# A change to a kernel

A Trainium2 kernel in Tile for eight cores. Each change is traced through the code before it is run; then its result is given, and at the end why.

## The inputs

From the reference program:

~~~python
D_MODEL = 1024
BATCH = 1
SEQ = 512
DEPTH = 2
D_FF = 2816
MLSTM_HEADS = 4
MLSTM_HEAD_DIM = 64
MLSTM_WIDTH = MLSTM_HEADS * MLSTM_HEAD_DIM
MLSTM_CHUNK = 64
SSM_HEADS = 8
SSM_HEAD_DIM = 64
SSM_WIDTH = SSM_HEADS * SSM_HEAD_DIM
SSM_STATE = 128
SSM_GROUPS = 2
SSM_CONV = 4
SSM_CONV_DIM = SSM_WIDTH + 2 * SSM_GROUPS * SSM_STATE
SSM_CHUNK = 128
DIFF_HEADS = 4
DIFF_QK_DIM = 32
DIFF_V_DIM = 64
DIFF_WIDTH = DIFF_HEADS * DIFF_V_DIM
Q_BLOCK = 128
REL_BUCKETS = 32
REL_MAX_DIST = 128
D_MIX = MLSTM_WIDTH + SSM_WIDTH + DIFF_WIDTH
IN_SPLIT_SIZES = (MLSTM_WIDTH, MLSTM_WIDTH, MLSTM_WIDTH, MLSTM_WIDTH, MLSTM_HEADS, MLSTM_HEADS,
                  SSM_WIDTH, SSM_CONV_DIM, SSM_HEADS,
                  2 * DIFF_HEADS * DIFF_QK_DIM, 2 * DIFF_HEADS * DIFF_QK_DIM, DIFF_WIDTH)
D_IN = sum(IN_SPLIT_SIZES)
NORM_EPS = 1e-6
kernel_name = 'hymba_style_mlstm_ssd_diffattn_macaron'
~~~

The reference program's inputs, by name, type and shape, before any split over the cores:

~~~text
x: bfloat16 [1, 512, 1024]
ffn1_norm_w: bfloat16 [2, 1024]
ffn1_w_gate: bfloat16 [2, 1024, 2816]
ffn1_w_up: bfloat16 [2, 1024, 2816]
ffn1_w_down: bfloat16 [2, 2816, 1024]
mix_norm_w: bfloat16 [2, 1024]
w_in: bfloat16 [2, 1024, 3344]
mlstm_gate_bias: bfloat16 [2, 2, 4]
mlstm_norm_w: bfloat16 [2, 256]
ssm_conv_w: bfloat16 [2, 4, 1024]
ssm_conv_b: bfloat16 [2, 1024]
ssm_dt_bias: bfloat16 [2, 8]
ssm_A_log: bfloat16 [2, 8]
ssm_D: bfloat16 [2, 8]
ssm_norm_w: bfloat16 [2, 512]
diff_q_norm_w: bfloat16 [2, 2, 32]
diff_k_norm_w: bfloat16 [2, 2, 32]
diff_lambda: bfloat16 [2, 4, 32]
diff_subln_w: bfloat16 [2, 64]
rel_bias: bfloat16 [32, 4]
w_out: bfloat16 [2, 1024, 1024]
ffn2_norm_w: bfloat16 [2, 1024]
ffn2_w_gate: bfloat16 [2, 1024, 2816]
ffn2_w_up: bfloat16 [2, 1024, 2816]
ffn2_w_down: bfloat16 [2, 2816, 1024]
~~~

## The kernel

This version passes the check below.

~~~python
import contextlib
import math
import ml_dtypes
import numpy as np
import concourse.bass as bass
from concourse import mybir
BF = mybir.dt.bfloat16
F32 = mybir.dt.float32
ACTF = mybir.ActivationFunctionType
OP = mybir.AluOpType
AX = mybir.AxisListType
ALL = ("core_a", "core_b", "hbm")
P = 128
NB = 4
NG = 2
nb = NB // NG
TT = nb * P
NK = 8
FF = 352
EPS = 1e-6
GROUPS = [list(range(8))]
def input_shard_spec():
    col3 = (None, None, ALL)
    return {
        "x": col3,
        "ffn1_w_gate": col3, "ffn1_w_up": col3, "ffn1_w_down": (None, ALL, None),
        "ffn2_w_gate": col3, "ffn2_w_up": col3, "ffn2_w_down": (None, ALL, None),
        "w_out": col3,
        "ffn1_norm_w": (None, ALL), "ffn2_norm_w": (None, ALL), "mix_norm_w": (None, ALL),
    }
def _t5_bucket(n):
    n = np.maximum(n, 0)
    nf = np.maximum(n, 1).astype(np.float32)
    large = 16 + (np.log(nf / np.float32(16)) / np.float32(math.log(128 / 16)) * np.float32(16)).astype(np.int32)
    large = np.minimum(large, 31)
    return np.where(n < 16, n, large)
def _consts():
    i = np.arange(P)
    ident = np.eye(P, dtype=np.float32)
    triu = (i[:, None] <= i[None, :]).astype(np.float32)
    lows = (i[:, None] > i[None, :]).astype(np.float32)
    ones = np.ones((P, P), np.float32)
    e127 = np.zeros((P, P), np.float32)
    e127[127, :] = 1
    cf = np.concatenate([ident, triu, lows, ones, e127], axis=1)
    neg = np.float32(-1e30)
    mask_st = np.where(i[:, None] > i[None, :], neg, 0).astype(np.float32)
    mask_ts = np.where(i[None, :] > i[:, None], neg, 0).astype(np.float32)
    flip = ident[::-1].copy()
    cb = np.concatenate([ident, flip, mask_st, mask_ts, ones], axis=1).astype(ml_dtypes.bfloat16)
    rel = 511 - np.arange(640)
    bk = _t5_bucket(rel)
    oh = np.zeros((64, 640), np.float32)
    for j, (r, b) in enumerate(zip(rel, bk)):
        if r >= 0:
            oh[b, j] = 1
        else:
            oh[32, j] = neg
    oh = oh.astype(ml_dtypes.bfloat16)
    sel = np.zeros((8, 10), np.float32)
    for c in range(8):
        sel[c, 0 if c < 4 else 1] = 1
        sel[c, 2 + 4 * (c // 4): 6 + 4 * (c // 4)] = 1
    return cf, cb, oh, sel
def kernel(tc, ins, outs):
    nc = tc.nc
    out = outs[0]
    cf_np, cb_np, oh_np, sel_np = _consts()
    cf_d = nc.inline_tensor(cf_np, name="constf")
    cb_d = nc.inline_tensor(cb_np, name="constb")
    oh_d = nc.inline_tensor(oh_np, name="conoh")
    sel_d = nc.inline_tensor(sel_np, name="consel")
    strip_d = nc.dram_tensor("strip_scratch", [1, 640], BF)
    V, S, T, G = nc.vector, nc.scalar, nc.tensor, nc.gpsimd
    SYNC = mybir.DependencyInfo(mybir.DependencyClass.Sync, mybir.DependencyReason.DATA)
    with contextlib.ExitStack() as es:
        wp = es.enter_context(tc.sbuf_pool(name="wp", bufs=1))
        cp = es.enter_context(tc.sbuf_pool(name="cp", bufs=1))
        wk = es.enter_context(tc.sbuf_pool(name="wk", bufs=2))
        pm = es.enter_context(tc.psum_pool(name="pm", bufs=8))
        def big(shape, name):
            return pm.tile(shape, F32, name=name, tag="big")
        def small(shape, dt, name):
            return pm.tile(shape, dt, name=name, tag="big")
        def work(shape, dt, name, bufs=2):
            return wk.tile(shape, dt, name=name, tag=name, bufs=bufs)
        c = nc.sync.partition_id()
        h = c % 4
        g2 = c // 4
        dma = nc.sync.dma_start
        cb = cp.tile([P, 5 * P], BF, name="cb")
        x0 = cp.tile([P, NB, P], BF, name="x0")
        nw_b = cp.tile([P, 3, 2], BF, name="nw_b")
        nwf = cp.tile([P, 6], F32, name="nwf")
        cf = cp.tile([P, 5 * P], F32, name="cf")
        identb = cb[:, 0:P]
        flipb = cb[:, P:2 * P]
        mask_st = cb[:, 2 * P:3 * P]
        mask_ts = cb[:, 3 * P:4 * P]
        onesb = cb[:, 4 * P:5 * P]
        identf = cf[:, 0:P]
        triu = cf[:, P:2 * P]
        lows = cf[:, 2 * P:3 * P]
        onesf = cf[:, 3 * P:4 * P]
        e127 = cf[:, 4 * P:5 * P]
        selt = cp.tile([P, 10], F32, name="selt")
        cwc = cp.tile([P, 3, 8], BF, name="cwc")
        cbr = cp.tile([1, 3, 2, P], BF, name="cbr")
        gbi = cp.tile([P, 2, 2], BF, name="gbi")
        dtb = cp.tile([P, 2], BF, name="dtb")
        alg = cp.tile([P, 2], BF, name="alg")
        dsk = cp.tile([P, 2], BF, name="dsk")
        lamt = cp.tile([P, 2, 4, 32], BF, name="lamt")
        qkw = cp.tile([64, 2, 2], BF, name="qkw")
        wyb = cp.tile([P, 2, 2], BF, name="wyb")
        rbt = cp.tile([64, 1], BF, name="rbt")
        oht = cp.tile([64, 640], BF, name="oht")
        W = {}
        def items_ffn(nm, l):
            wgu = wp.tile([P, NK, 2 * FF], BF, name=f"wgu_{nm}_{l}", tag="wgu", bufs=3)
            wd = wp.tile([P, 3, 1024], BF, name=f"wd_{nm}_{l}", tag="wd", bufs=3)
            W[nm, l] = (wgu, wd)
            wg = ins[nm + "_w_gate"][l].rearrange("(k p) n -> p k n", p=P)
            wu = ins[nm + "_w_up"][l].rearrange("(k p) n -> p k n", p=P)
            hk = NK // 2
            it = []
            for q in range(2):
                ks = slice(q * hk, (q + 1) * hk)
                it.append((wgu[:, ks, 0:FF], wg[:, ks, :]))
                it.append((wgu[:, ks, FF:2 * FF], wu[:, ks, :]))
            dn = ins[nm + "_w_down"][l]
            it.append((wd[:, 0:2, :], dn[0:256, :].rearrange("(j p) n -> p j n", p=P)))
            it.append((wd[0:96, 2, :], dn[256:352, :]))
            return it
        def items_mix(l):
            wa = wp.tile([P, NK, 512], BF, name=f"wa_{l}", tag="wa", bufs=1)
            wx = wp.tile([P, NK, 320], BF, name=f"wx_{l}", tag="wx", bufs=1)
            wgt = wp.tile([P, NK, 4], BF, name=f"wgt_{l}")
            wo = wp.tile([P, 8, P], BF, name=f"wo_{l}")
            W["m", l] = (wa, wx, wgt, wo)
            wi = ins["w_in"][l].rearrange("(k p) n -> p k n", p=P)
            it = []
            it.append((wx[:, :, 0:128], wi[:, :, bass.ds(2056 + g2 * 128, 128)]))
            it.append((wx[:, :, 128:256], wi[:, :, bass.ds(2312 + g2 * 128, 128)]))
            it.append((wx[:, :, 256:320], wi[:, :, bass.ds(1544 + c * 64, 64)]))
            for j, o in enumerate([1024 + h, 2568 + c, 1028 + h]):
                it.append((wgt[:, :, j:j + 1], wi[:, :, bass.ds(o, 1)]))
            offs = [2576 + h * 64, 2832 + h * 64, h * 64, 256 + h * 64, 512 + h * 64, 3088 + h * 64,
                    768 + h * 64, 1032 + c * 64]
            for j, o in enumerate(offs):
                it.append((wa[:, :, j * 64:(j + 1) * 64], wi[:, :, bass.ds(o, 64)]))
            wod = ins["w_out"][l]
            it.append((wo[0:64, 0:4, :], wod[0:256].rearrange("(r q) n -> q r n", q=64)))
            it.append((wo[0:64, 4:8, :], wod[768:1024].rearrange("(r q) n -> q r n", q=64)))
            it.append((wo[64:128, :, :], wod[256:768].rearrange("(r q) n -> q r n", q=64)))
            return it
        def items_small():
            it = [(selt[:], sel_d[bass.ds(c, 1), :].partition_broadcast(P))]
            cw = ins["ssm_conv_w"].rearrange("l k f -> f (l k)")
            cbv = ins["ssm_conv_b"]
            for i, (o, n) in enumerate([(512 + g2 * 128, 128), (768 + g2 * 128, 128), (c * 64, 64)]):
                it.append((cwc[0:n, i, :], cw[bass.ds(o, n), :]))
                it.append((cbr[:, i, :, 0:n], cbv[:, bass.ds(o, n)].unsqueeze(0)))
            gb = ins["mlstm_gate_bias"].rearrange("l a f -> (l a) f")
            it.append((gbi[:].rearrange("p l a -> p (l a)").unsqueeze(2), gb[:, bass.ds(h, 1)].partition_broadcast(P)))
            for t, nm in [(dtb, "ssm_dt_bias"), (alg, "ssm_A_log"), (dsk, "ssm_D")]:
                it.append((t[:].unsqueeze(2), ins[nm][:, bass.ds(c, 1)].partition_broadcast(P)))
            it.append((lamt[:].rearrange("p l a d -> p (l a d)"),
                       ins["diff_lambda"].rearrange("l a d -> (l a d)").unsqueeze(0).partition_broadcast(P)))
            it.append((qkw[:, 0, :], ins["diff_q_norm_w"].rearrange("l a b -> (a b) l")))
            it.append((qkw[:, 1, :], ins["diff_k_norm_w"].rearrange("l a b -> (a b) l")))
            it.append((wyb[0:64, 0, :], ins["mlstm_norm_w"][:, bass.ds(h * 64, 64)].rearrange("l f -> f l")))
            it.append((wyb[0:64, 1, :], ins["diff_subln_w"].rearrange("l f -> f l")))
            it.append((wyb[64:128, 0, :], ins["ssm_norm_w"][:, bass.ds(c * 64, 64)].rearrange("l f -> f l")))
            it.append((rbt[0:32, :], ins["rel_bias"][:, bass.ds(h, 1)]))
            it.append((oht[:], oh_d[:, :]))
            return it
        paced = []
        def issue(item, after=None):
            with nc.allow_non_contiguous_dma("parameter columns"):
                i = dma(out=item[0], in_=item[1])
            if after is not None:
                tc.add_manual_dep(i.ins, after.ins.name, SYNC, reason="pace the weight loads")
        def event(inst):
            if paced:
                for item in paced.pop(0)():
                    issue(item, inst)
        nwi = [(nw_b[:, j, :], ins[nm].rearrange("l f -> f l"))
               for j, nm in enumerate(["ffn1_norm_w", "mix_norm_w", "ffn2_norm_w"])]
        for it in [(x0[:], ins["x"][0].rearrange("(b p) f -> p b f", p=P)), (cb[:], cb_d[:, :])] + nwi:
            issue(it)
        first = items_ffn("ffn1", 0)
        for it in first[0:4]:
            issue(it)
        G.memset(cwc[64:128, 2, :], 0.0)
        G.memset(rbt[32:64, :], 1.0)
        mh = cp.tile([P, 8], F32, name="mh")
        G.memset(mh[:], -0.5)
        V.tensor_copy(nwf[:], nw_b[:].rearrange("p a l -> p (a l)"))
        resid = cp.tile([P, NB, P], F32, name="resid")
        dg = [cp.tile([P, 8, P], BF, name=f"dg{b}") for b in range(NB)]
        xgf = [cp.tile([P, 8, TT // 2 + nb], F32, name=f"xg{g}") for g in range(NG)]
        xg = [t[:].bitcast(BF) for t in xgf]
        yg = [cp.tile([P, 8, TT], BF, name=f"yg{g}") for g in range(NG)]
        sg = [cp.tile([P, 8, nb], F32, name=f"sg{g}") for g in range(NG)]
        xbc = cp.tile([P, 3, 3 + 512], BF, name="xbc")
        kdT = cp.tile([64, 512], BF, name="kdT")
        tmv = cp.tile([P, NB, 4, 65], BF, name="tmv")
        G.memset(xbc[:, :, 0:3], 0.0)
        for b in range(NB):
            G.memset(tmv[:, b, 2, 64:65], 1.0)
        nsem = 60
        shared = [t[:] for t in dg + xgf + yg + sg]
        cc = es.enter_context(tc.collective(replica_groups=GROUPS, shared_outs=shared, sems=nsem))
        semi = [0]
        def exchange(dst, src, **pat):
            sem = cc.sems[semi[0]]
            semi[0] += 1
            inc = cc.remote_dma_broadcast_einops(dst, src, remote_sem=sem, **pat)
            cc.wait_inc(sem, inc, acquire=[dst])
        def gather(dst, src):
            exchange(dst, src, repeat="R p f -> S p R f")
        prep = {}
        def prepare_shared():
            lp = small([1, 512], F32, "lp")
            line = cp.tile([1, 640], BF, name="line")
            T.matmul(lp[:], lhsT=rbt[:], rhs=oht[:, 0:512], start=True, stop=True)
            S.copy(line[:, 0:512], lp[:])
            lp2 = small([1, 128], F32, "lp2")
            T.matmul(lp2[:], lhsT=rbt[:], rhs=oht[:, 512:640], start=True, stop=True)
            S.copy(line[:, 512:640], lp2[:])
            dma(out=strip_d[:, :], in_=line[:])
            strip = cp.tile([P, 512], BF, name="strip")
            src = strip_d[0:1, 0:512]
            dma(out=strip[:], in_=bass.AP(src.tensor, src.offset, [[1, P], [1, 512]]))
            prep["strip"] = strip
            cw5 = cp.tile([P, 3, 8], BF, name="cw5")
            V.tensor_scalar(cw5[:], cwc[:], 0.5, None, OP.mult)
            V.tensor_scalar(cbr[:, 0:2], cbr[:, 0:2], 0.5, None, OP.mult)
            V.tensor_scalar(cbr[:, 2, :, 0:64], cbr[:, 2, :, 0:64], 0.5, None, OP.mult)
            lamp = cp.tile([P, 2, 2, 32], F32, name="lamp")
            for l in range(2):
                lam4 = lamt[:, l].rearrange("p (a b) d -> p a b d", a=2)
                V.tensor_tensor(lamp[:, l], lam4[:, :, 0, :], lam4[:, :, 1, :], OP.mult)
            ls = cp.tile([P, 2, 2], F32, name="ls")
            V.tensor_reduce(ls[:], lamp[:], AX.X, OP.add)
            S.activation(ls[:], ls[:], ACTF.Exp)
            nlam = cp.tile([P, 2], F32, name="nlam")
            an = cp.tile([P, 2, nb, 2], F32, name="an")
            G.memset(an[:], -1.0)
            sgn = cp.tile([P, nb, 2], F32, name="sgn")
            G.memset(sgn[:], -1.0)
            G.memset(sgn[:, :, 0:1], 1.0)
            ea = cp.tile([P, 2], F32, name="eal")
            S.activation(ea[:], alg[:], ACTF.Exp)
            bias3 = cp.tile([P, 2, nb, 3], F32, name="bias3")
            dskf = cp.tile([P, 2], F32, name="dskf")
            V.tensor_copy(dskf[:], dsk[:])
            qkf = cp.tile([64, 2, 2], F32, name="qkf")
            V.tensor_scalar(qkf[:, 0, :], qkw[:, 0, :], 32 ** -0.5, None, OP.mult)
            V.tensor_copy(qkf[:, 1, :], qkw[:, 1, :])
            wy = cp.tile([P, 2, 2], F32, name="wy")
            V.tensor_copy(wy[64:128, 0, :], wyb[64:128, 0, :])
            for l in range(2):
                lam_init = 0.8 - 0.6 * math.exp(-0.3 * l)
                V.scalar_tensor_tensor(nlam[:, l:l + 1], ls[:, l, 1:2], -lam_init, ls[:, l, 0:1], OP.add, OP.subtract)
                for j in range(nb):
                    V.tensor_scalar(an[:, l, j, 0:1], ea[:, l:l + 1], -1.0, None, OP.mult)
                    V.tensor_copy(bias3[:, l, j, 0:1], gbi[:, l, 0:1])
                    V.tensor_copy(bias3[:, l, j, 1:2], dtb[:, l:l + 1])
                    V.tensor_copy(bias3[:, l, j, 2:3], gbi[:, l, 1:2])
                V.tensor_tensor(wy[0:64, 0, l:l + 1], wyb[0:64, 0, l:l + 1], selt[0:64, 0:1], OP.mult)
                V.scalar_tensor_tensor(wy[0:64, 1, l:l + 1], wyb[0:64, 1, l:l + 1], 1.0 - lam_init, selt[0:64, 1:2], OP.mult, OP.mult)
                diag = cp.tile([P, 3, 4, P], BF, name=f"diag{l}", tag="diag", bufs=2)
                for i in range(3):
                    V.tensor_tensor(diag[:, i], identb.unsqueeze(1).to_broadcast([P, 4, P]),
                                    cw5[:, i, 4 * l:4 * l + 4].unsqueeze(2).to_broadcast([P, 4, P]), OP.mult)
                prep[l] = dict(an=an[:, l], bias3=bias3[:, l], dsk=dskf[:, l:l + 1], nlam=nlam[:, l:l + 1],
                               wq=qkf[:, 0, l:l + 1], wk=qkf[:, 1, l:l + 1], diag=diag,
                               wyo=wy[0:64, 0, l:l + 1], wyd=wy[0:64, 1, l:l + 1], wys=wy[64:128, 0, l:l + 1])
            prep["sgn"] = sgn
        def rpow(dst, src, scale, n, name):
            t = wk.tile([P, n], F32, name=name + "_ms", tag=f"rp_ms{n}", bufs=4)
            V.tensor_scalar(t[:], src, scale, EPS, OP.mult, OP.add)
            G.tensor_tensor(dst, t[:], mh[:, 0:n], OP.pow)
        def rs(g):
            return resid[:, g * nb:(g + 1) * nb, :].rearrange("p b t -> p (b t)")
        def send_x(g, wcol):
            pxf = work([P, TT // 2 + nb], F32, "px", 3)
            px = pxf[:].bitcast(BF)
            sq = work([P, TT], BF, "sqx")
            S.activation(sq[:], rs(g), ACTF.Square)
            V.tensor_scalar(px[:, 0:TT], rs(g), wcol, None, OP.mult)
            sp = small([P, nb], F32, "ssx")
            for j in range(nb):
                T.matmul(sp[:, j:j + 1], lhsT=sq[:, j * P:(j + 1) * P], rhs=onesb[:, 0:1], start=True, stop=True)
            i = V.tensor_copy(pxf[:, TT // 2:TT // 2 + nb], sp[:])
            gather(xgf[g][:], pxf[:])
            event(i)
        def get_r(g):
            ss = work([P, nb], F32, "ssr", 4)
            V.tensor_reduce(ss[:], xgf[g][:, :, TT // 2:TT // 2 + nb].rearrange("p r j -> p j r"), AX.X, OP.add)
            r = work([P, nb], F32, "r", 4)
            rpow(r[:], ss[:], 1.0 / 1024, nb, "r")
            hr = work([P, nb], F32, "hr", 4)
            V.tensor_scalar(hr[:], r[:], 0.5, None, OP.mult)
            return r, hr
        def ffn_a(g, nm, l):
            wgu, wd = W[nm, l]
            r, hr = get_r(g)
            h2 = work([P, nb], F32, "h2", 4)
            V.tensor_tensor(h2[:], hr[:], r[:], OP.mult)
            for j in range(nb):
                b = g * nb + j
                xs = [xg[g][:, k, j * P:(j + 1) * P] for k in range(NK)]
                gp = big([P, FF], "gp")
                up = big([P, FF], "up")
                for k in range(NK):
                    T.matmul(gp[:], lhsT=xs[k], rhs=wgu[:, k, 0:FF], start=k == 0, stop=k == NK - 1)
                    T.matmul(up[:], lhsT=xs[k], rhs=wgu[:, k, FF:2 * FF], start=k == 0, stop=k == NK - 1)
                th = work([P, FF], F32, "th")
                S.activation(th[:], gp[:], ACTF.Tanh, scale=hr[:, j:j + 1])
                t = work([P, FF], F32, "tg")
                V.scalar_tensor_tensor(t[:], th[:], 1.0, gp[:], OP.add, OP.mult)
                hh = work([P, FF], BF, "hh")
                V.scalar_tensor_tensor(hh[:], up[:], h2[:, j:j + 1], t[:], OP.mult, OP.mult)
                tp = small([P, 3, P], BF, "htp")
                ht = work([P, 3, P], BF, "ht")
                for q in range(3):
                    w = min(P, FF - q * P)
                    T.transpose(tp[0:w, q, :], hh[:, q * P:q * P + w], identb)
                V.tensor_copy(ht[:, 0:2, :], tp[:, 0:2, :])
                S.copy(ht[0:96, 2, :], tp[0:96, 2, :])
                ds = work([P, 8, P], BF, "dsend", 3)
                for n in range(2):
                    dn = big([P, 512], "dn")
                    for q in range(3):
                        w = min(P, FF - q * P)
                        T.matmul(dn[:], lhsT=ht[0:w, q, :], rhs=wd[0:w, q, n * 512:(n + 1) * 512], start=q == 0, stop=q == 2)
                    o = ds[:, 4 * n:4 * n + 4, :].rearrange("p a f -> p (a f)")
                    i = S.copy(o, dn[:]) if n == 0 else V.tensor_copy(o, dn[:])
                exchange(dg[b][:], ds[:], rearrange="R p S f -> S p R f")
                event(i)
        def ffn_b(g):
            acc = small([P, TT], F32, "acc")
            for j in range(nb):
                b = g * nb + j
                for r in range(8):
                    T.matmul(acc[:, j * P:(j + 1) * P], lhsT=dg[b][:, r, :], rhs=identb, start=r == 0, stop=r == 7)
            V.scalar_tensor_tensor(rs(g), acc[:], 0.5, rs(g), OP.mult, OP.add)
        mst = {}
        def bc(ap2, n):
            return ap2.unsqueeze(2).to_broadcast([ap2.shape[0], ap2.shape[1], n])
        def mixer_a(l, g):
            wa, wx, wgt, wo = W["m", l]
            pr = prep[l]
            t0 = g * TT
            B = range(nb)
            if g == 0:
                m0 = work([P, 1], F32, "m0")
                V.memset(m0[:], 0.0)
                mst.update(ssm=None, ssmb=None, C=None, Cb=None, m=m0[:])
            x = xg[g]
            r, hr = get_r(g)
            dr = work([P, nb, P], F32, "dr")
            V.tensor_tensor(dr[:], identf.unsqueeze(1).to_broadcast([P, nb, P]), bc(r[:], P), OP.mult)
            gt = small([P, nb, 4], F32, "gt")
            for j in B:
                for k in range(NK):
                    T.matmul(gt[:, j, 0:3], lhsT=x[:, k, j * P:(j + 1) * P], rhs=wgt[:, k, 0:3], start=k == 0, stop=k == NK - 1)
            xpa = big([P, 2, TT], "xpa")
            for i in range(2):
                for k in range(NK):
                    T.matmul(xpa[:, i, :], lhsT=wx[:, k, i * P:(i + 1) * P], rhs=x[:, k, 0:TT], start=k == 0, stop=k == NK - 1)
            xpx = big([64, TT], "xpx")
            for k in range(NK):
                T.matmul(xpx[:], lhsT=wx[:, k, 256:320], rhs=x[:, k, 0:TT], start=k == 0, stop=k == NK - 1)
            rbp = small([P, TT], F32, "rbp")
            T.matmul(rbp[:], lhsT=onesf, rhs=dr[:].rearrange("p j t -> p (j t)"), start=True, stop=True)
            rb = work([P, TT], F32, "rb")
            S.copy(rb[:], rbp[:])
            cw = slice(3 + t0, 3 + t0 + TT)
            V.tensor_tensor(xbc[:, 0:2, cw], xpa[:], rb[:].unsqueeze(1).to_broadcast([P, 2, TT]), OP.mult)
            V.tensor_tensor(xbc[0:64, 2, cw], xpx[:], rb[0:64, :], OP.mult)
            aps = []
            for j in B:
                ap_ = big([P, 512], "ap")
                for k in range(NK):
                    T.matmul(ap_[:], lhsT=x[:, k, j * P:(j + 1) * P], rhs=wa[:, k, :], start=k == 0, stop=k == NK - 1)
                aps.append(ap_)
            pre = work([P, nb, 3], F32, "pre")
            V.tensor_tensor(pre[:], gt[:, :, 0:3], bc(r[:], 3), OP.mult)
            V.tensor_tensor(pre[:], pre[:], pr["bias3"], OP.add)
            ip = pre[:, :, 0]
            vv = work([P, nb, 2], F32, "vv")
            V.tensor_tensor(vv[:], pre[:, :, 1:3], prep["sgn"][:], OP.mult)
            av = work([P, nb, 2], F32, "av")
            V.scalar_tensor_tensor(av[:], vv[:], -1.0, vv[:], OP.mult, OP.min)
            ee = work([P, nb, 2], F32, "ee")
            S.activation(ee[:], av[:], ACTF.Exp)
            y0 = work([P, nb, 2], F32, "y0")
            V.tensor_scalar(y0[:], ee[:], -0.30685, 1.0, OP.mult, OP.add)
            V.tensor_tensor(y0[:], y0[:], ee[:], OP.mult)
            e2 = work([P, nb, 2], F32, "e2")
            S.activation(e2[:], y0[:], ACTF.Exp)
            nu = work([P, nb, 2], F32, "nu")
            V.scalar_tensor_tensor(nu[:], ee[:], 1.0, e2[:], OP.add, OP.subtract)
            de = work([P, nb, 2], F32, "de")
            V.scalar_tensor_tensor(de[:], ee[:], 1.0, e2[:], OP.add, OP.add)
            V.reciprocal(de[:], de[:])
            V.tensor_tensor(nu[:], nu[:], de[:], OP.mult)
            V.scalar_tensor_tensor(y0[:], nu[:], 2.0, y0[:], OP.mult, OP.add)
            sp = work([P, nb, 2], F32, "sp")
            V.scalar_tensor_tensor(sp[:], vv[:], 0.0, y0[:], OP.max, OP.add)
            lf = work([P, nb, 2], F32, "lfg")
            V.tensor_tensor(lf[:], sp[:], pr["an"], OP.mult)
            lff = lf[:].rearrange("p j a -> p (j a)")
            lm = work([P, nb * 2, P], F32, "lm")
            V.tensor_tensor(lm[:], lows.unsqueeze(1).to_broadcast([P, nb * 2, P]), bc(lff, P), OP.mult)
            lm4 = lm[:].rearrange("p (j a) t -> p j a t", a=2)
            di = work([P, nb, P], F32, "di")
            V.tensor_tensor(di[:], identf.unsqueeze(1).to_broadcast([P, nb, P]), bc(ip, P), OP.mult)
            cps = small([P, 3, nb, 2], F32, "cps")
            for i, m in enumerate([triu, onesf, lows]):
                T.matmul(cps[:, i].rearrange("p j a -> p (j a)"), lhsT=m, rhs=lff, start=True, stop=True)
            dps = small([P, 2, nb, P], F32, "dps")
            for j in B:
                T.matmul(dps[:, 0, j, :], lhsT=lm4[:, j, 0, :], rhs=triu, start=True, stop=False)
                T.matmul(dps[:, 0, j, :], lhsT=identb, rhs=mask_st, start=False, stop=True)
            T.matmul(dps[:, 1], lhsT=triu, rhs=lm4[:, :, 1, :], start=True, stop=False)
            T.matmul(dps[:, 1], lhsT=onesf, rhs=di[:], start=False, stop=False)
            T.matmul(dps[:, 1], lhsT=identb, rhs=mask_ts.unsqueeze(1).to_broadcast([P, nb, P]), start=False, stop=True)
            cs = work([P, 3, nb, 2], F32, "cs")
            V.tensor_copy(cs[:], cps[:])
            ds = work([P, nb, P], F32, "ds")
            S.activation(ds[:], dps[:, 0], ACTF.Exp)
            es_ = work([P, 2, nb], F32, "es")
            S.activation(es_[:], cs[:, 0:2, :, 0], ACTF.Exp)
            mx = work([P, nb], F32, "mx")
            V.tensor_reduce(mx[:], dps[:, 1], AX.X, OP.max)
            mxl = small([P, nb], F32, "mxl")
            T.matmul(mxl[:], lhsT=e127, rhs=mx[:], start=True, stop=True)
            mm = work([P, nb + 1], F32, "mm", 3)
            V.tensor_copy(mm[:, 0:1], mst["m"])
            for j in B:
                V.scalar_tensor_tensor(mm[:, j + 1:j + 2], cs[:, 1, j, 1:2], mm[:, j:j + 1], mxl[:, j:j + 1], OP.add, OP.max)
            mst["m"] = mm[:, nb:nb + 1]
            ar = work([P, 4, nb], F32, "ar")
            tb_ = work([P, nb], F32, "tb_")
            V.tensor_tensor(tb_[:], cs[:, 0, :, 1], mm[:, 0:nb], OP.add)
            mt = work([P, nb], F32, "mt")
            V.tensor_tensor(mt[:], tb_[:], mx[:], OP.max)
            V.tensor_scalar(ar[:, 1, :], mt[:], -1.0, None, OP.mult)
            V.tensor_tensor(ar[:, 0, :], tb_[:], mt[:], OP.subtract)
            t4 = work([P, 2, nb], F32, "t4")
            V.scalar_tensor_tensor(t4[:, 0, :], cs[:, 2, :, 1], -math.log(8.0), ip, OP.add, OP.add)
            V.tensor_tensor(t4[:, 1, :], cs[:, 1, :, 1], mm[:, 0:nb], OP.add)
            V.tensor_tensor(ar[:, 2:4, :], t4[:], mm[:, 1:nb + 1].unsqueeze(1).to_broadcast([P, 2, nb]), OP.subtract)
            ea = work([P, 4, nb], F32, "ea")
            S.activation(ea[:], ar[:], ACTF.Exp)
            dm = work([P, nb, P], F32, "dm")
            for j in B:
                S.activation(dm[:, j, :], dps[:, 1, j, :], ACTF.Exp, bias=ar[:, 1, j:j + 1])
            sq = work([P, nb, 128], F32, "sqd")
            to = work([P, nb, 128], F32, "to")
            hz = work([P, nb, 64], F32, "hz")
            for j in B:
                S.activation(sq[:, j, :], aps[j][:, 0:128], ACTF.Square, scale=r[:, j:j + 1])
            s4 = work([P, nb * 4], F32, "s4")
            V.tensor_reduce(s4[:], sq[:].rearrange("p j (a d) -> p (j a) d", d=32), AX.X, OP.add)
            r4 = work([P, nb * 4], F32, "r4")
            rpow(r4[:], s4[:], 1.0 / 32, nb * 4, "r4")
            for j in B:
                b = g * nb + j
                S.activation(tmv[:, b, :, 0:64], aps[j][:, 128:384].rearrange("p (a d) -> p a d", a=4), ACTF.Copy, scale=r[:, j:j + 1])
                S.activation(to[:, j, :], aps[j][:, 384:512], ACTF.Tanh, scale=hr[:, j:j + 1])
                V.tensor_scalar(hz[:, j, :], aps[j][:, 448:512], hr[:, j:j + 1], None, OP.mult)
            r4r = work([P, nb, 4], F32, "r4r")
            V.tensor_tensor(r4r[:], r4[:].rearrange("p (j a) -> p j a", a=4), bc(r[:], 4), OP.mult)
            qb = work([P, nb, 128], BF, "qb")
            for j in B:
                V.tensor_tensor(qb[:, j, :].rearrange("p (a d) -> p a d", a=4), aps[j][:, 0:128].rearrange("p (a d) -> p a d", a=4),
                                bc(r4r[:, j, :], 32), OP.mult)
            so = work([P, nb, 64], F32, "so")
            G.tensor_scalar(so[:], to[:, :, 0:64], 0.5, 0.5, OP.mult, OP.add)
            sz = work([P, nb, 64], F32, "sz")
            V.scalar_tensor_tensor(sz[:], to[:, :, 64:128], 1.0, hz[:], OP.add, OP.mult)
            tq = small([64, 4, TT], BF, "tq")
            for j in B:
                b = g * nb + j
                tj = slice(j * P, (j + 1) * P)
                T.transpose(tq[:, 0, tj], tmv[:, b, 0, 0:64], identb)
                T.transpose(tq[:, 1, tj], tmv[:, b, 1, 0:64], identb)
                T.transpose(tq[:, 2, tj], qb[:, j, 0:64], identb)
                T.transpose(tq[:, 3, tj], qb[:, j, 64:128], identb)
            qt = work([64, 2, TT], BF, "qt")
            V.tensor_copy(qt[:], tq[:, 0:2, :])
            dqT = work([64, TT], BF, "dqT")
            S.activation(dqT[:], tq[:, 2, :], ACTF.Copy, scale=pr["wq"])
            S.activation(kdT[:, t0:t0 + TT], tq[:, 3, :], ACTF.Copy, scale=pr["wk"])
            ac = work([P, 3, TT], BF, "ac")
            cva = big([P, 2, TT], "cva")
            cvx = big([64, TT], "cvx")
            for i in range(3):
                n = P if i < 2 else 64
                dst = cva[:, i, :] if i < 2 else cvx[:]
                for k in range(4):
                    T.matmul(dst, lhsT=pr["diag"][0:n, i, k, 0:n], rhs=xbc[0:n, i, t0 + k:t0 + k + TT], start=k == 0, stop=False)
                T.matmul(dst, lhsT=cbr[:, i, l, 0:n], rhs=onesb[0:1, 0:1].to_broadcast([1, TT]), start=False, stop=True)
            tca = work([P, 2, TT], F32, "tca")
            S.activation(tca[:], cva[:], ACTF.Tanh)
            tcx = work([64, TT], F32, "tcx")
            S.activation(tcx[:], cvx[:], ACTF.Tanh)
            V.scalar_tensor_tensor(ac[:, 0:2, :], tca[:], 1.0, cva[:], OP.add, OP.mult)
            V.scalar_tensor_tensor(ac[0:64, 2, :], tcx[:], 1.0, cvx[:], OP.add, OP.mult)
            sT = small([P, nb, P], F32, "sT")
            for j in B:
                tj = slice(j * P, (j + 1) * P)
                T.matmul(sT[:, j, :], lhsT=ac[:, 0, tj], rhs=ac[:, 1, tj], start=True, stop=True)
            pT = work([P, nb, P], BF, "pT")
            V.tensor_tensor(pT[:], sT[:], ds[:], OP.mult)
            tb = small([P, nb, 192], BF, "tb")
            for j in B:
                tj = slice(j * P, (j + 1) * P)
                T.transpose(tb[:, j, 0:128], ac[:, 0, tj], identb)
                T.transpose(tb[:, j, 128:192], ac[0:64, 2, tj], identb[0:64, 0:64])
            bt = work([P, nb, 192], BF, "bt")
            V.tensor_copy(bt[:], tb[:])
            xd = work([P, nb, 64], BF, "xd")
            V.tensor_tensor(xd[:], bt[:, :, 128:192], bc(sp[:, :, 0], 64), OP.mult)
            xw = work([P, nb, 64], BF, "xw")
            V.tensor_tensor(xw[:], xd[:], ds[:, :, 127:128].to_broadcast([P, nb, 64]), OP.mult)
            yp = small([P, 2, nb, 64], F32, "yp")
            stp = small([P, nb, 64], F32, "stp")
            for j in B:
                if g * nb + j < NB - 1:
                    T.matmul(stp[:, j, :], lhsT=bt[:, j, 0:128], rhs=xw[:, j, :], start=True, stop=True)
                T.matmul(yp[:, 0, j, :], lhsT=pT[:, j, :], rhs=xd[:, j, :], start=True, stop=True)
            y1 = work([P, nb, 64], F32, "y1")
            V.scalar_tensor_tensor(y1[:], bt[:, :, 128:192], pr["dsk"], yp[:, 0], OP.mult, OP.add)
            for j in B:
                b = g * nb + j
                if b > 0:
                    T.matmul(yp[:, 1, j, :], lhsT=ac[:, 1, j * P:(j + 1) * P], rhs=mst["ssmb"], start=True, stop=True)
                    V.scalar_tensor_tensor(y1[:, j, :], yp[:, 1, j, :], es_[:, 0, j:j + 1], y1[:, j, :], OP.mult, OP.add)
                if b < NB - 1:
                    ns = work([P, 64], F32, "ns")
                    nsb = work([P, 64], BF, "nsb")
                    if b > 0:
                        V.scalar_tensor_tensor(ns[:], mst["ssm"], es_[:, 1, j:j + 1], stp[:, j, :], OP.mult, OP.add)
                    else:
                        V.tensor_copy(ns[:], stp[:, j, :])
                    V.tensor_copy(nsb[:], ns[:])
                    mst["ssm"], mst["ssmb"] = ns[:], nsb[:]
            y2 = work([P, nb, 64], F32, "y2")
            V.tensor_tensor(y2[:], y1[:], sz[:], OP.mult)
            ysq = work([P, nb, 64], F32, "ysq")
            yss = work([P, nb], F32, "yss", 3)
            for j in B:
                i = S.activation(ysq[:, j, :], y2[:, j, :], ACTF.Square, accum_out=yss[:, j:j + 1])
            gather(sg[g][:], yss[:])
            event(i)
            yt = work([P, nb, 128], BF, "yt")
            sm = small([P, nb, P], F32, "sm")
            pmt = work([P, nb, P], BF, "pmt")
            dsum = work([P, nb], F32, "dsum")
            tpm = small([P, nb, P], BF, "tpm")
            for j in B:
                tj = slice(j * P, (j + 1) * P)
                T.matmul(sm[:, j, :], lhsT=qt[:, 0, tj], rhs=qt[:, 1, tj], start=True, stop=True)
                V.scalar_tensor_tensor(pmt[:, j, :], sm[:, j, :], 0.125, dm[:, j, :], OP.mult, OP.mult, accum_out=dsum[:, j:j + 1])
                T.transpose(tpm[:, j, :], pmt[:, j, :], identb)
            pmT = work([P, nb, P], BF, "pmT")
            S.copy(pmT[:], tpm[:])
            kw = work([P, nb, 64], BF, "kw")
            V.tensor_tensor(kw[:], tmv[:, g * nb:(g + 1) * nb, 1, 0:64], bc(ea[:, 2, :], 64), OP.mult)
            hn = small([P, nb, 64], F32, "hn")
            cst = small([64, nb, 68], F32, "cst")
            for j in B:
                b = g * nb + j
                T.matmul(hn[:, j, :], lhsT=pmT[:, j, :], rhs=tmv[:, b, 2, 0:64], start=True, stop=True)
                if b < NB - 1:
                    T.matmul(cst[:, j, 0:65], lhsT=kw[:, j, :], rhs=tmv[:, b, 2, :], start=True, stop=True)
            hi = small([P, nb, 68], F32, "hi")
            it = work([P, nb, 65], F32, "it")
            for j in B:
                b = g * nb + j
                if b > 0:
                    T.matmul(hi[:, j, 0:65], lhsT=qt[:, 0, j * P:(j + 1) * P], rhs=mst["Cb"], start=True, stop=True)
                    S.activation(it[:, j, :], hi[:, j, 0:65], ACTF.Copy, scale=ea[:, 0, j:j + 1])
                else:
                    G.memset(it[:, j, :], 0.0)
                if b < NB - 1:
                    ncs = work([64, 65], F32, "ncs")
                    ncb = work([64, 65], BF, "ncb")
                    if b > 0:
                        V.scalar_tensor_tensor(ncs[:], mst["C"], ea[0:64, 3, j:j + 1], cst[:, j, 0:65], OP.mult, OP.add)
                    else:
                        V.tensor_copy(ncs[:], cst[:, j, 0:65])
                    V.tensor_copy(ncb[:], ncs[:])
                    mst["C"], mst["Cb"] = ncs[:], ncb[:]
            num = work([P, nb, 64], F32, "num")
            V.tensor_tensor(num[:], it[:, :, 0:64], hn[:], OP.add)
            den = work([P, nb], F32, "den")
            V.tensor_tensor(den[:], it[:, :, 64], dsum[:], OP.add)
            V.scalar_tensor_tensor(den[:], den[:], -1.0, den[:], OP.mult, OP.max)
            V.tensor_tensor(den[:], den[:], ea[:, 1, :], OP.max)
            V.reciprocal(den[:], den[:])
            hm = work([P, nb, 64], F32, "hm")
            V.tensor_tensor(hm[:], num[:], bc(den[:], 64), OP.mult)
            hsq = work([P, nb, 64], F32, "hsq")
            hss = work([P, nb], F32, "hss")
            for j in B:
                S.activation(hsq[:, j, :], hm[:, j, :], ACTF.Square, accum_out=hss[:, j:j + 1])
            rh = work([P, nb], F32, "rh")
            rpow(rh[:], hss[:], 1.0 / 64, nb, "rh")
            for j in B:
                V.scalar_tensor_tensor(yt[:, j, 0:64], hm[:, j, :], rh[:, j:j + 1], so[:, j, :], OP.mult, OP.mult)
            ll = work([P, nb, 2], F32, "ll")
            pps = []
            for j in B:
                b = g * nb + j
                n = (b + 1) * P
                tj = slice(j * P, (j + 1) * P)
                pp = []
                for i in range(2):
                    sc = big([P, 512], "sc")
                    T.matmul(sc[:, 0:n], lhsT=dqT[32 * i:32 * i + 32, tj], rhs=kdT[32 * i:32 * i + 32, 0:n], start=True, stop=False)
                    T.matmul(sc[:, 0:n], lhsT=flipb, rhs=prep["strip"][:, 512 - n:512], start=False, stop=True)
                    nm = work([P, 1], F32, "nm", 4)
                    V.tensor_reduce(nm[:], sc[:, 0:n], AX.X, OP.max, negate=True)
                    pi = work([P, 512], BF, "pi", 4)
                    S.activation(pi[:, 0:n], sc[:, 0:n], ACTF.Exp, bias=nm[:], accum_out=ll[:, j, i:i + 1])
                    pp.append(pi)
                pps.append(pp)
            od = small([P, nb, 64], F32, "od")
            osq = work([P, nb, 64], F32, "osq")
            oss = work([P, nb], F32, "oss")
            for j in B:
                b = g * nb + j
                n = (b + 1) * P
                V.reciprocal(ll[:, j, :], ll[:, j, :])
                V.tensor_tensor(ll[:, j, 1:2], ll[:, j, 1:2], pr["nlam"], OP.mult)
                p2 = work([P, 512], BF, "p2s")
                V.tensor_scalar(p2[:, 0:n], pps[j][1][:, 0:n], ll[:, j, 1:2], None, OP.mult)
                aa = work([P, 512], BF, "aa")
                V.scalar_tensor_tensor(aa[:, 0:n], pps[j][0][:, 0:n], ll[:, j, 0:1], p2[:, 0:n], OP.mult, OP.add)
                ta = small([P, 4, P], BF, "ta")
                for q in range(b + 1):
                    T.transpose(ta[:, q, :], aa[:, q * P:(q + 1) * P], identb)
                at = work([P, 4, P], BF, "at")
                S.copy(at[:, 0:b + 1, :], ta[:, 0:b + 1, :])
                for q in range(b + 1):
                    T.matmul(od[:, j, :], lhsT=at[:, q, :], rhs=tmv[:, q, 3, 0:64], start=q == 0, stop=q == b)
                S.activation(osq[:, j, :], od[:, j, :], ACTF.Square, accum_out=oss[:, j:j + 1])
            ro = work([P, nb], F32, "ro")
            rpow(ro[:], oss[:], 1.0 / 64, nb, "ro")
            yd = work([P, nb, 64], BF, "yd")
            V.tensor_tensor(yd[:], od[:], bc(ro[:], 64), OP.mult)
            gsq = work([P, nb, 8], F32, "gsq")
            gss = work([P, nb], F32, "gss")
            V.tensor_tensor(gsq[:], sg[g][:].rearrange("p r j -> p j r"), selt[:, 2:10].unsqueeze(1).to_broadcast([P, nb, 8]), OP.mult)
            V.tensor_reduce(gss[:], gsq[:], AX.X, OP.add)
            rg = work([P, nb], F32, "rg")
            rpow(rg[:], gss[:], 1.0 / 256, nb, "rg")
            V.tensor_tensor(yt[:, :, 64:128], y2[:], bc(rg[:], 64), OP.mult)
            t1 = small([P, 2, TT], BF, "t1")
            for j in B:
                tj = slice(j * P, (j + 1) * P)
                T.transpose(t1[:, 0, tj], yt[:, j, :], identb)
                T.transpose(t1[0:64, 1, tj], yd[:, j, :], identb)
            yo = work([P, TT], BF, "yo", 3)
            S.activation(yo[64:128, :], t1[64:128, 0, :], ACTF.Copy, scale=pr["wys"])
            ym = work([64, TT], F32, "ym")
            S.activation(ym[:], t1[0:64, 0, :], ACTF.Copy, scale=pr["wyo"])
            i = V.scalar_tensor_tensor(yo[0:64, :], t1[0:64, 1, :], pr["wyd"], ym[:], OP.mult, OP.add)
            gather(yg[g][:], yo[:])
            event(i)
        def mixer_b(l, g):
            wo = W["m", l][3]
            acc = small([P, TT], F32, "acc")
            for r in range(8):
                T.matmul(acc[:], lhsT=wo[:, r, :], rhs=yg[g][:, r, :], start=r == 0, stop=r == 7)
            V.tensor_tensor(rs(g), acc[:], rs(g), OP.add)
        store = {}
        def take(key, a, b_):
            def f():
                if key not in store:
                    store[key] = items_mix(key[1]) if key[0] == "m" else items_ffn(*key)
                return store[key][a:b_]
            return f
        store["ffn1", 0] = first
        store["s", 0] = items_small()
        def chain(*fs):
            return lambda: [x for f in fs for x in f()]
        paced.append(chain(lambda: first[4:6] + [(cf[:], cf_d[:, :])], take(("m", 0), 0, 2)))
        paced.append(chain(take(("m", 0), 2, 3), take(("s", 0), 0, 8), take(("m", 0), 3, 6)))
        paced.append(chain(take(("s", 0), 8, 30), take(("m", 0), 6, 9)))
        paced.append(take(("m", 0), 9, 12))
        paced.append(take(("m", 0), 12, 17))
        def spread(key, n, per):
            for q in range(0, n, per):
                paced.append(take(key, q, q + per))
        def pad(n):
            while len(paced) < n:
                paced.append(lambda: [])
        spread(("ffn2", 0), 6, 1)
        spread(("ffn1", 1), 6, 1)
        spread(("m", 1), 17, 3)
        spread(("ffn2", 1), 6, 1)
        def finish(g):
            fb = work([P, TT], BF, "fb")
            S.copy(fb[:], rs(g))
            ft = small([P, nb, P], BF, "ft")
            for j in range(nb):
                T.transpose(ft[:, j, :], fb[:, j * P:(j + 1) * P], identb)
            fo = work([P, nb, P], BF, "fo")
            V.tensor_copy(fo[:], ft[:])
            gather(yg[g][:], fo[:].rearrange("p j f -> p (j f)"))
            yv = yg[g][:].rearrange("p r (j f) -> p r j f", j=nb)
            for j in range(nb):
                b = g * nb + j
                dma(out=out[0, b * P:(b + 1) * P, :].rearrange("p (r f) -> p r f", r=8), in_=yv[:, :, j, :])
        def f1(l, g):
            ffn_a(g, "ffn1", l)
            ffn_b(g)
            send_x(g, nwf[:, 2 + l:3 + l])
        def f2(l, g):
            ffn_a(g, "ffn2", l)
            ffn_b(g)
            if l == 0:
                send_x(g, nwf[:, 1:2])
            else:
                finish(g)
        def mb(l, g):
            mixer_b(l, g)
            send_x(g, nwf[:, 4 + l:5 + l])
        for g in range(NG):
            tx = small([P, nb, P], BF, "tx")
            for j in range(nb):
                T.transpose(tx[:, j, :], x0[:, g * nb + j, :], identb)
            V.tensor_copy(rs(g), tx[:].rearrange("p j t -> p (j t)"))
            send_x(g, nwf[:, 0:1])
        f1(0, 0)
        prepare_shared()
        mixer_a(0, 0)
        f1(0, 1)
        mb(0, 0)
        mixer_a(0, 1)
        f2(0, 0)
        mb(0, 1)
        f1(1, 0)
        f2(0, 1)
        mixer_a(1, 0)
        f1(1, 1)
        mb(1, 0)
        mixer_a(1, 1)
        f2(1, 0)
        mb(1, 1)
        f2(1, 1)
~~~

## The check

Each version is built for the chip and then run in the instruction-level simulator with its race detector on. The run must end, and the outputs must be finite and agree with the reference within bounds. A version can fail by a data race, a semaphore race, a deadlock, NaN or inf, wrong values, a read of memory that it has not written, or a refusal by the build. The simulator fills memory that was never written with NaN and refuses most reads of bytes that still belong to an earlier tile. Tile gives a tile its slot at its first write; tiles of one tag take their slots in the order in which the code first writes them, while other ready work may be reordered; a deadlock over slots is found when the kernel is built. The race detector takes semaphore waits and drains, with what follows from them, as order. Queue order serves between TensorE's matmuls and transposes, except in the row-tile case below; on another engine it does not order a compute instruction's write after an earlier compute instruction's read, whatever the distance. It also counts as data races, when nothing orders them, two engines on one PSUM bank and 32-partition quadrant, reads included; two matmuls from different row tiles of one tiling mode into one bank and quadrant; and two Pool instructions in which different Q7 cores both read or both write the same 16 partitions, the cores being counted from each operand's start partition. A wait on an engine's compute instruction covers its earlier compute instructions. Most reads of SBUF or PSUM bytes last written under another tensor's name are refused, padding included.

## Change 1, to the kernel above

~~~diff
--- before.py
+++ after.py
@@ -181,10 +181,22 @@
                 i = dma(out=item[0], in_=item[1])
             if after is not None:
                 tc.add_manual_dep(i.ins, after.ins.name, SYNC, reason="pace the weight loads")
+        store = {}
+        def pending(key):
+            if key not in store:
+                store[key] = items_mix(key[1]) if key[0] == "m" else items_ffn(*key)
+            return store[key]
+        def ensure(key):
+            for item in pending(key):
+                issue(item)
+            store[key] = []
         def event(inst):
             if paced:
-                for item in paced.pop(0)():
-                    issue(item, inst)
+                for key, n in paced.pop(0):
+                    todo = pending(key)
+                    for item in todo[:n]:
+                        issue(item, inst)
+                    del todo[:n]
         nwi = [(nw_b[:, j, :], ins[nm].rearrange("l f -> f l"))
                for j, nm in enumerate(["ffn1_norm_w", "mix_norm_w", "ffn2_norm_w"])]
         for it in [(x0[:], ins["x"][0].rearrange("(b p) f -> p b f", p=P)), (cb[:], cb_d[:, :])] + nwi:
@@ -192,6 +204,9 @@
         first = items_ffn("ffn1", 0)
         for it in first[0:4]:
             issue(it)
+        store["ffn1", 0] = first[4:6]
+        store["c"] = [(cf[:], cf_d[:, :])]
+        store["s"] = items_small()
         G.memset(cwc[64:128, 2, :], 0.0)
         G.memset(rbt[32:64, :], 1.0)
         mh = cp.tile([P, 8], F32, name="mh")
@@ -222,6 +237,8 @@
             exchange(dst, src, repeat="R p f -> S p R f")
         prep = {}
         def prepare_shared():
+            ensure("c")
+            ensure("s")
             lp = small([1, 512], F32, "lp")
             line = cp.tile([1, 640], BF, name="line")
             T.matmul(lp[:], lhsT=rbt[:], rhs=oht[:, 0:512], start=True, stop=True)
@@ -306,6 +323,7 @@
             V.tensor_scalar(hr[:], r[:], 0.5, None, OP.mult)
             return r, hr
         def ffn_a(g, nm, l):
+            ensure((nm, l))
             wgu, wd = W[nm, l]
             r, hr = get_r(g)
             h2 = work([P, nb], F32, "h2", 4)
@@ -341,6 +359,7 @@
                     i = S.copy(o, dn[:]) if n == 0 else V.tensor_copy(o, dn[:])
                 exchange(dg[b][:], ds[:], rearrange="R p S f -> S p R f")
                 event(i)
+                yield
         def ffn_b(g):
             acc = small([P, TT], F32, "acc")
             for j in range(nb):
@@ -352,6 +371,7 @@
         def bc(ap2, n):
             return ap2.unsqueeze(2).to_broadcast([ap2.shape[0], ap2.shape[1], n])
         def mixer_a(l, g):
+            ensure(("m", l))
             wa, wx, wgt, wo = W["m", l]
             pr = prep[l]
             t0 = g * TT
@@ -388,6 +408,7 @@
                 for k in range(NK):
                     T.matmul(ap_[:], lhsT=x[:, k, j * P:(j + 1) * P], rhs=wa[:, k, :], start=k == 0, stop=k == NK - 1)
                 aps.append(ap_)
+            yield
             pre = work([P, nb, 3], F32, "pre")
             V.tensor_tensor(pre[:], gt[:, :, 0:3], bc(r[:], 3), OP.mult)
             V.tensor_tensor(pre[:], pre[:], pr["bias3"], OP.add)
@@ -461,6 +482,7 @@
             dm = work([P, nb, P], F32, "dm")
             for j in B:
                 S.activation(dm[:, j, :], dps[:, 1, j, :], ACTF.Exp, bias=ar[:, 1, j:j + 1])
+            yield
             sq = work([P, nb, 128], F32, "sqd")
             to = work([P, nb, 128], F32, "to")
             hz = work([P, nb, 64], F32, "hz")
@@ -498,6 +520,7 @@
             dqT = work([64, TT], BF, "dqT")
             S.activation(dqT[:], tq[:, 2, :], ACTF.Copy, scale=pr["wq"])
             S.activation(kdT[:, t0:t0 + TT], tq[:, 3, :], ACTF.Copy, scale=pr["wk"])
+            yield
             ac = work([P, 3, TT], BF, "ac")
             cva = big([P, 2, TT], "cva")
             cvx = big([64, TT], "cvx")
@@ -513,6 +536,7 @@
             S.activation(tcx[:], cvx[:], ACTF.Tanh)
             V.scalar_tensor_tensor(ac[:, 0:2, :], tca[:], 1.0, cva[:], OP.add, OP.mult)
             V.scalar_tensor_tensor(ac[0:64, 2, :], tcx[:], 1.0, cvx[:], OP.add, OP.mult)
+            yield
             sT = small([P, nb, P], F32, "sT")
             for j in B:
                 tj = slice(j * P, (j + 1) * P)
@@ -560,6 +584,7 @@
                 i = S.activation(ysq[:, j, :], y2[:, j, :], ACTF.Square, accum_out=yss[:, j:j + 1])
             gather(sg[g][:], yss[:])
             event(i)
+            yield
             yt = work([P, nb, 128], BF, "yt")
             sm = small([P, nb, P], F32, "sm")
             pmt = work([P, nb, P], BF, "pmt")
@@ -616,6 +641,7 @@
             rpow(rh[:], hss[:], 1.0 / 64, nb, "rh")
             for j in B:
                 V.scalar_tensor_tensor(yt[:, j, 0:64], hm[:, j, :], rh[:, j:j + 1], so[:, j, :], OP.mult, OP.mult)
+            yield
             ll = work([P, nb, 2], F32, "ll")
             pps = []
             for j in B:
@@ -633,6 +659,7 @@
                     S.activation(pi[:, 0:n], sc[:, 0:n], ACTF.Exp, bias=nm[:], accum_out=ll[:, j, i:i + 1])
                     pp.append(pi)
                 pps.append(pp)
+            yield
             od = small([P, nb, 64], F32, "od")
             osq = work([P, nb, 64], F32, "osq")
             oss = work([P, nb], F32, "oss")
@@ -657,6 +684,7 @@
             rpow(ro[:], oss[:], 1.0 / 64, nb, "ro")
             yd = work([P, nb, 64], BF, "yd")
             V.tensor_tensor(yd[:], od[:], bc(ro[:], 64), OP.mult)
+            yield
             gsq = work([P, nb, 8], F32, "gsq")
             gss = work([P, nb], F32, "gss")
             V.tensor_tensor(gsq[:], sg[g][:].rearrange("p r j -> p j r"), selt[:, 2:10].unsqueeze(1).to_broadcast([P, nb, 8]), OP.mult)
@@ -682,28 +710,14 @@
             for r in range(8):
                 T.matmul(acc[:], lhsT=wo[:, r, :], rhs=yg[g][:, r, :], start=r == 0, stop=r == 7)
             V.tensor_tensor(rs(g), acc[:], rs(g), OP.add)
-        store = {}
-        def take(key, a, b_):
-            def f():
-                if key not in store:
-                    store[key] = items_mix(key[1]) if key[0] == "m" else items_ffn(*key)
-                return store[key][a:b_]
-            return f
-        store["ffn1", 0] = first
-        store["s", 0] = items_small()
-        def chain(*fs):
-            return lambda: [x for f in fs for x in f()]
-        paced.append(chain(lambda: first[4:6] + [(cf[:], cf_d[:, :])], take(("m", 0), 0, 2)))
-        paced.append(chain(take(("m", 0), 2, 3), take(("s", 0), 0, 8), take(("m", 0), 3, 6)))
-        paced.append(chain(take(("s", 0), 8, 30), take(("m", 0), 6, 9)))
-        paced.append(take(("m", 0), 9, 12))
-        paced.append(take(("m", 0), 12, 17))
+        paced.append([(("ffn1", 0), 2), ("c", 1), (("m", 0), 2)])
+        paced.append([(("m", 0), 1), ("s", 8), (("m", 0), 3)])
+        paced.append([("s", 22), (("m", 0), 3)])
+        paced.append([(("m", 0), 3)])
+        paced.append([(("m", 0), 5)])
         def spread(key, n, per):
             for q in range(0, n, per):
-                paced.append(take(key, q, q + per))
-        def pad(n):
-            while len(paced) < n:
-                paced.append(lambda: [])
+                paced.append([(key, per)])
         spread(("ffn2", 0), 6, 1)
         spread(("ffn1", 1), 6, 1)
         spread(("m", 1), 17, 3)
@@ -722,39 +736,39 @@
                 b = g * nb + j
                 dma(out=out[0, b * P:(b + 1) * P, :].rearrange("p (r f) -> p r f", r=8), in_=yv[:, :, j, :])
         def f1(l, g):
-            ffn_a(g, "ffn1", l)
+            yield from ffn_a(g, "ffn1", l)
             ffn_b(g)
             send_x(g, nwf[:, 2 + l:3 + l])
         def f2(l, g):
-            ffn_a(g, "ffn2", l)
+            yield from ffn_a(g, "ffn2", l)
             ffn_b(g)
             if l == 0:
                 send_x(g, nwf[:, 1:2])
             else:
                 finish(g)
-        def mb(l, g):
+        def mix(l, g):
+            if l == 0 and g == 0:
+                prepare_shared()
+            yield from mixer_a(l, g)
+            yield
             mixer_b(l, g)
             send_x(g, nwf[:, 4 + l:5 + l])
+        def chain_gen(*gens):
+            for q in gens:
+                yield from q
+                yield
+        def weave(a, b, pattern):
+            for ch in pattern:
+                next(a if ch == "A" else b, None)
         for g in range(NG):
             tx = small([P, nb, P], BF, "tx")
             for j in range(nb):
                 T.transpose(tx[:, j, :], x0[:, g * nb + j, :], identb)
             V.tensor_copy(rs(g), tx[:].rearrange("p j t -> p (j t)"))
             send_x(g, nwf[:, 0:1])
-        f1(0, 0)
-        prepare_shared()
-        mixer_a(0, 0)
-        f1(0, 1)
-        mb(0, 0)
-        mixer_a(0, 1)
-        f2(0, 0)
-        mb(0, 1)
-        f1(1, 0)
-        f2(0, 1)
-        mixer_a(1, 0)
-        f1(1, 1)
-        mb(1, 0)
-        mixer_a(1, 1)
-        f2(1, 0)
-        mb(1, 1)
-        f2(1, 1)
+        t0 = chain_gen(f1(0, 0), mix(0, 0), f2(0, 0), f1(1, 0), mix(1, 0), f2(1, 0))
+        t1 = chain_gen(f1(0, 1), mix(0, 1), f2(0, 1), f1(1, 1), mix(1, 1), f2(1, 1))
+        weave(t0, t1, "AAA" "AAABAABAABAA" "BBBABBABBABB" "AAABAABBAABAABAA" "BBBABBABBABB" "BBBBBB")
+        for t in (t0, t1):
+            for _ in t:
+                pass
~~~

### Trace

1. The hunks in order.
   - `pending` and `ensure` are new; `event` now pops `(key, n)` pairs and deletes the items it issued.
   - `store` is seeded with `first[4:6]`, `"c"` (cf) and `"s"` (small parameters).
   - `prepare_shared` calls `ensure("c")` and `ensure("s")`; `ffn_a` and `mixer_a` call `ensure` on their weights.
   - One `yield` per block is added in `ffn_a`; eight are added in `mixer_a` (tags of `wk`, PSUM tag `big`, dict `mst`, `kdT`, `tmv`, `xbc`).
   - `take`/`chain`/`pad` go; `paced` holds counts.
   - `f1`, `f2`, `mix` become generators; `chain_gen` and `weave` replace the fixed call list.

2. Steps per generator. `ffn_a` yields twice (nb = 2) and the chain yields after the tail, so f1 and f2 take 3 steps. `mixer_a` yields 8 times, `mix` once more, the chain once: 10 steps, where s9 ends with the `yg` gather and s10 is `mixer_b` plus `send_x`.

3. The weave by hand.
   - "AAA": f1(0,0).
   - Next 12: mix(0,0) s1-s3, f1(0,1) 1, s4 s5, f1 2, s6 s7, f1 3, s8 s9.
   - Next 12: mix(0,1) s1-s3, mix(0,0) s10, s4 s5, f2(0,0) 1, s6 s7, f2 2, s8 s9.
   - Next 16: f2(0,0) 3, f1(1,0) 1 2, mix(0,1) s10, f1(1,0) 3, mix(1,0) s1, f2(0,1) 1 2, s2 s3, f2 3, s4 s5, f1(1,1) 1, s6 s7.
   - Next 12: f1(1,1) 2 3, mix(1,1) s1, mix(1,0) s8, s2 s3, mix(1,0) s9, s4 s5, mix(1,0) s10, s6 s7.
   - Six B: s8 s9 s10, f2(1,1) 1 2 3. The closing loop runs f2(1,0). Every step of both chains runs once.

4. Does a mixer read the wrong recurrent state? `mst["m"]` is advanced in s2, `ssm` in s5, `C` in s6. mix(1,1) s2 comes after mix(1,0) s7, and mix(0,1) starts after mix(0,0) s9. The reset `mst.update(ssm=None, ...)` sits in mix(1,0) s1, after mix(0,1) s9. The chain is intact.

5. Are shared key and value buffers overwritten early? mix(1,1) s3 writes `kdT[:, 256:512]` and `tmv` blocks 2 and 3 while mix(1,0) s8 reads `tmv[:, q, 3, 0:64]` for q of 0 and 1: disjoint. mix(1,0) s1 rewrites `xbc` columns 3 to 258 after mix(0,1) s4 was traced; s3 rewrites `kdT[:, 0:256]` after mix(0,1) s7. Tile orders those write-after-read pairs, since the code order is right.

6. Are weights loaded before use? Events map one to one onto `paced` entries: p0-p4 start-up, p5-p10 ffn2/0, p11-p16 ffn1/1, p17-p22 m/1, p23-p28 ffn2/1.
   - Two initial `send_x` and f1(0,0)'s three events consume p0-p4: ffn1/0 (2), cf, small 8 + the rest of 19, m/0 2+1+3+3+3+5 = 17 of 17. Thus `ensure` in mix(0,0) finds nothing left.
   - f1(0,1) 1 is event 6 (p5); mix(0,0) s10 is event 11 (p10), so ffn2/0 is complete before f2(0,0) 1.
   - f2(0,0) 3 is event 16 (p15); five of six ffn1/1 items are out, and `ensure` in f1(1,0) issues the sixth before the matmuls are traced. p16 then finds an empty list.
   - f1(1,0) 2, mix(0,1) s10 and f1(1,0) 3 are events 18, 19, 20: 9 of m/1's 17; `ensure` in mix(1,0) s1 issues 8 more. p20-p22 issue none.
   - mix(1,0) s5 is event 24 (p23); mix(1,1) s5 is event 29 (p28). ffn2/1 is complete before f2(1,1).

7. Can a load wait for its own consumers? `wa` and `wx` have bufs=1; the first m/1 write is at f1(1,0) 2, after the last m/0 readers in mix(0,1) s1. `wgu`/`wd` have bufs=3; the fourth tile is ffn2/1, first written at event 24, long after f1(0,1)'s reads of ffn1/0. `wo_0` is read in mix(0,1) s10, after `wo_1`'s tile may exist, but its name, hence tag, differs. No load depends on a later reader.

8. Can interleaved work tags deadlock? Of the tiles that cross yields in a mixer, `y2`, `yt`, `yd`, `ll`, `dqT`, `ea`, `so` are one per call, bufs=2, and at most two mixers overlap; the one before them has passed s9. `pi` has 4 slots and four tiles per call: mix(1,1) s7 follows mix(1,0) s8, which reads the previous four. `r` and `hr` have 4; between s1 and s3 of mix(1,0) only f2(0,1) adds one. `dsend`, `px`, `yo` and `yss` are freed by sends that need nothing later in the code.

9. PSUM tag `big`, 8 slots. Across yields only `gt` (s1 to s2) and two `ap` (s1 to s3) stay live. The tightest place is mix(1,0) s1 followed by f2(0,1) 1 2, which asks for ten tiles in turn from five free slots: gp, up, htp, dn, dn per block, each released by its own copies. In mix(1,1), s8 of mix(1,0) adds od and two ta: 3 + 3 fits. Neither place needs a tile behind the one waiting. Banks stay one per tile, so the woven threads never share one live.

10. Remote exchanges. 2 + 12 × 3 = 38 semaphores against `nsem = 60`, each used once. All cores trace the same order. A peer's next write to `xgf[g]`, `dg[b]`, `sg[g]` or `yg[g]` still follows, within thread g, an exchange that needs this core's reads: the next `send_x` needs `dg` computed from `xg`, the next `sg` comes after a `yg` sent after `sg` was read. Cross-thread order was not what protected them. Can f2(1,1) before f2(1,0) disturb anything? They use `yg[1]` and `yg[0]`, and disjoint output rows.

11. Names and first writes. `items_small()` only builds access-pattern pairs, and its tiles exist by then. `cf` is issued at event 1. `t0` and `t1` at kernel level do not reach `mixer_a`, which binds its own. Each generator keeps its own `r`, `hr`, `aps`, `pps`. No engine operand changes, and SBUF tags are the same.

12. Weighing: no fault found. The riskiest new access is mix(1,0) s1 holding `gt` and `aps` across f2(0,1); the closing line is `bufs=8` of `pm`, with `aps` readers in s3 needing only SBUF tiles. The residue is scheduling of collectives in the new order. The forecast is that it passes.

Verdict before the run: it passes the check (chance of passing: 83 in 100).

### Result

The version passed the check.

## Why change 1 passed

A near version read memory that it had not written, or went out of bounds:

~~~text
concourse.bass_interp.WorkerFailure: Worker process crashed during simulation: 1 (exit code 1), 2 (exit code 1), 3 (exit code 1), 4 (exit code 1), 5 (exit code 1), 6 (exit code 1), 7 (exit code 1), 8 (exit code 1)
Worker 1 raised RuntimeError: Attempt to read data for sbuf tensor wd_ffn1_1_1226 (id: 256) accessed memory that's uninitialized
(The other workers' errors are in this exception's `raised`, and on stderr.)
~~~

From that version to this one (the hunks that bear on the fault; 2 others are left out):

~~~diff
--- before.py
+++ after.py
@@ -182,8 +182,20 @@
             if after is not None:
                 tc.add_manual_dep(i.ins, after.ins.name, SYNC, reason="pace the weight loads")
+        store = {}
+        def pending(key):
+            if key not in store:
+                store[key] = items_mix(key[1]) if key[0] == "m" else items_ffn(*key)
+            return store[key]
+        def ensure(key):
+            for item in pending(key):
+                issue(item)
+            store[key] = []
         def event(inst):
             if paced:
-                for item in paced.pop(0)():
-                    issue(item, inst)
+                for key, n in paced.pop(0):
+                    todo = pending(key)
+                    for item in todo[:n]:
+                        issue(item, inst)
+                    del todo[:n]
         nwi = [(nw_b[:, j, :], ins[nm].rearrange("l f -> f l"))
                for j, nm in enumerate(["ffn1_norm_w", "mix_norm_w", "ffn2_norm_w"])]
@@ -307,4 +324,5 @@
             return r, hr
         def ffn_a(g, nm, l):
+            ensure((nm, l))
             wgu, wd = W[nm, l]
             r, hr = get_r(g)
@@ -354,4 +372,5 @@
             return ap2.unsqueeze(2).to_broadcast([ap2.shape[0], ap2.shape[1], n])
         def mixer_a(l, g):
+            ensure(("m", l))
             wa, wx, wgt, wo = W["m", l]
             pr = prep[l]
@@ -692,26 +711,12 @@
                 T.matmul(acc[:], lhsT=wo[:, r, :], rhs=yg[g][:, r, :], start=r == 0, stop=r == 7)
             V.tensor_tensor(rs(g), acc[:], rs(g), OP.add)
-        store = {}
-        def take(key, a, b_):
-            def f():
-                if key not in store:
-                    store[key] = items_mix(key[1]) if key[0] == "m" else items_ffn(*key)
-                return store[key][a:b_]
-            return f
-        store["ffn1", 0] = first
-        store["s", 0] = items_small()
-        def chain(*fs):
-            return lambda: [x for f in fs for x in f()]
-        paced.append(chain(lambda: first[4:6] + [(cf[:], cf_d[:, :])], take(("m", 0), 0, 2)))
-        paced.append(chain(take(("m", 0), 2, 3), take(("s", 0), 0, 8), take(("m", 0), 3, 6)))
-        paced.append(chain(take(("s", 0), 8, 30), take(("m", 0), 6, 9)))
-        paced.append(take(("m", 0), 9, 12))
-        paced.append(take(("m", 0), 12, 17))
+        paced.append([(("ffn1", 0), 2), ("c", 1), (("m", 0), 2)])
+        paced.append([(("m", 0), 1), ("s", 8), (("m", 0), 3)])
+        paced.append([("s", 22), (("m", 0), 3)])
+        paced.append([(("m", 0), 3)])
+        paced.append([(("m", 0), 5)])
         def spread(key, n, per):
             for q in range(0, n, per):
-                paced.append(take(key, q, q + per))
-        def pad(n):
-            while len(paced) < n:
-                paced.append(lambda: [])
+                paced.append([(key, per)])
         spread(("ffn2", 0), 6, 1)
         spread(("ffn1", 1), 6, 1)
~~~

It holds because `ensure((nm, l))` at the head of `ffn_a` issues any weight item still waiting before a matmul that reads it is traced. The place most easily broken is f1(1,0) step 1. The weave moves mix(0,1) s10, with its `send_x` event, behind the first two steps of f1(1,0). When f1(1,0) starts, 16 events have popped p0 to p15, so only five of the six ffn1/1 items are out.

The near version issued fixed slices, `return store[key][a:b_]`, and only from `event`. The sixth item, `(wd[0:96, 2, :], dn[256:352, :])`, belongs to p16, popped by event 17, which stands after block 0's down projection in that very step. The matmul with `rhs=wd[0:w, q, ...]` at q = 2 therefore precedes its load, and the message names `wd_ffn1_1_1226` as uninitialized. Tile orders a read only behind writes already traced; this rests on the code order and the message.

In the starting kernel `mb(0, 1)` supplied event 17 before `f1(1, 0)`. In the near version m/1 would also have been short, 9 of 17 items at mix(1,0) s1 (not run); `ensure(("m", l))` covers that.

On a chip. No chip run of this version is shown, and a pass in the simulator leaves that open.

The trace in hindsight. The forecast was right. Step 6 decided it: five of six ffn1/1 items out after event 16, the sixth issued by `ensure`, and p16 left with an empty list. The near version's message names the tile that sixth item fills. The recount agrees: 29 paced entries, 19 small items, 9 of 17 m/1 items before mix(1,0) s1, 38 exchanges against 60 semaphores. The pass settles the slot doubts of steps 8 and 9, since a deadlock over slots is found when the kernel is built, and, for the simulator, the order of exchanges in step 10. Step 12 named held PSUM tiles as the riskiest access; the near run shows that the pacing in step 6 was a place that did break.

To carry over. When a change reorders calls that also drive paced loads, recount the events before each first weight read, and check that a line ahead of the read issues whatever the pacing has not yet sent.
